# Feed-forward activations: on-chip transposes and a transposed scratch tensor replaced by a bf16 row scratch and transposing DMA loads

A Trainium2 kernel in raw Bass for eight cores, reviewed for correctness before it was run.

## The reference

~~~python
import jax, jax.numpy as jnp
from jax import lax
import numpy as np
D_MODEL = 2048
BATCH = 4
SEQ = 4096
DEPTH = 1
HEAD_DIM = 64
ATTN_WIDTH = D_MODEL // 2
CONV_WIDTH_CH = D_MODEL - ATTN_WIDTH
N_Q_HEADS = ATTN_WIDTH // HEAD_DIM
N_KV_HEADS = 4
GROUP = N_Q_HEADS // N_KV_HEADS
KV_WIDTH = N_KV_HEADS * HEAD_DIM
N_CONV_GROUPS = CONV_WIDTH_CH // HEAD_DIM
CONV_WIDTH = 3
WINDOW = 128
ROT_DIM = HEAD_DIM // 4
ROPE_THETA = 500000.0
D_FF = ((8 * D_MODEL // 3 + 255) // 256) * 256
IN_WIDTH = ATTN_WIDTH + 2 * KV_WIDTH + 3 * CONV_WIDTH_CH
SPLITS = [ATTN_WIDTH,
          ATTN_WIDTH + KV_WIDTH,
          ATTN_WIDTH + 2 * KV_WIDTH,
          ATTN_WIDTH + 2 * KV_WIDTH + CONV_WIDTH_CH,
          ATTN_WIDTH + 2 * KV_WIDTH + 2 * CONV_WIDTH_CH]
ATTN_SCALE = HEAD_DIM ** -0.5
DEEPNORM_ALPHA = (2 * DEPTH) ** 0.25
DEEPNORM_BETA = (8 * DEPTH) ** -0.25
LN_EPS = 1e-5
RMS_EPS = 1e-6
kernel_name = "hymba_conv_swa_sink_deepnorm_layer"
def _layer_norm(x, g, b):
    xf = x.astype(jnp.float32)
    mu = jnp.mean(xf, axis=-1, keepdims=True)
    var = jnp.mean(jnp.square(xf - mu), axis=-1, keepdims=True)
    y = (xf - mu) * lax.rsqrt(var + LN_EPS)
    return (y * g.astype(jnp.float32) + b.astype(jnp.float32)).astype(x.dtype)
def _rms_norm(x, g):
    xf = x.astype(jnp.float32)
    y = xf * lax.rsqrt(jnp.mean(jnp.square(xf), axis=-1, keepdims=True) + RMS_EPS)
    return (y * g.astype(jnp.float32)).astype(x.dtype)
def _partial_rope(t, positions):
    inv_freq = ROPE_THETA ** (-jnp.arange(0, ROT_DIM, 2, dtype=jnp.float32) / ROT_DIM)
    ang = positions.astype(jnp.float32)[..., None] * inv_freq
    cos = jnp.cos(ang)[:, :, None, :]
    sin = jnp.sin(ang)[:, :, None, :]
    tr = t[..., :ROT_DIM].astype(jnp.float32)
    t1, t2 = tr[..., :ROT_DIM // 2], tr[..., ROT_DIM // 2:]
    rot = jnp.concatenate([t1 * cos - t2 * sin, t2 * cos + t1 * sin], axis=-1).astype(t.dtype)
    return jnp.concatenate([rot, t[..., ROT_DIM:]], axis=-1)
def _sliding_window_attention(q, k, v, sinks):
    b, s = q.shape[0], q.shape[1]
    nb = s // WINDOW
    qb = q.reshape(b, nb, WINDOW, N_KV_HEADS, GROUP, HEAD_DIM)
    kb = k.reshape(b, nb, WINDOW, N_KV_HEADS, HEAD_DIM)
    vb = v.reshape(b, nb, WINDOW, N_KV_HEADS, HEAD_DIM)
    def with_prev(t):
        prev = jnp.concatenate([jnp.zeros_like(t[:, :1]), t[:, :-1]], axis=1)
        return jnp.concatenate([prev, t], axis=2)
    kk, vv = with_prev(kb), with_prev(vb)
    scores = jnp.einsum('bnqhgd,bnkhd->bnhgqk', qb, kk,
                        preferred_element_type=jnp.float32) * ATTN_SCALE
    qi = jnp.arange(WINDOW)[:, None]
    kj = jnp.arange(2 * WINDOW)[None, :]
    rel = qi + WINDOW - kj
    band = (rel >= 0) & (rel < WINDOW)
    first_block = (jnp.arange(nb) == 0)[:, None, None]
    valid = band[None] & ~(first_block & (kj < WINDOW)[None])
    scores = jnp.where(valid[None, :, None, None], scores, -jnp.inf)
    sink_col = jnp.broadcast_to(
        sinks.astype(jnp.float32).reshape(N_KV_HEADS, GROUP)[None, None, :, :, None, None],
        scores.shape[:-1] + (1,))
    probs = jax.nn.softmax(jnp.concatenate([scores, sink_col], axis=-1), axis=-1)[..., :-1]
    out = jnp.einsum('bnhgqk,bnkhd->bnqhgd', probs.astype(v.dtype), vv)
    return out.reshape(b, s, N_Q_HEADS * HEAD_DIM)
def _short_gated_conv(c_gate, b_gate, u, conv_w):
    z = c_gate * u
    s = z.shape[1]
    zp = jnp.pad(z, ((0, 0), (CONV_WIDTH - 1, 0), (0, 0)))
    y = conv_w[0] * zp[:, 0:s] + conv_w[1] * zp[:, 1:s + 1] + conv_w[2] * zp[:, 2:s + 2]
    return b_gate * y
def setup_inputs(seed: int = 0) -> dict:
    key = jax.random.key(seed)
    ks = jax.random.split(key, 16)
    f32 = jnp.float32
    x = jax.random.normal(ks[0], (BATCH, SEQ, D_MODEL), f32)
    offset = jax.random.randint(ks[1], (BATCH, 1), 0, 1024, dtype=jnp.int32)
    positions = (offset + jnp.arange(SEQ, dtype=jnp.int32)[None, :]).astype(jnp.int32)
    w_in = jax.random.normal(ks[2], (DEPTH, D_MODEL, IN_WIDTH), f32) * D_MODEL ** -0.5
    conv_w = jax.random.normal(ks[3], (DEPTH, CONV_WIDTH, CONV_WIDTH_CH), f32) * CONV_WIDTH ** -0.5
    sinks = jax.random.normal(ks[4], (DEPTH, N_Q_HEADS), f32) * 0.5
    g_attn = 1.0 + 0.02 * jax.random.normal(ks[5], (DEPTH, ATTN_WIDTH), f32)
    g_conv = 1.0 + 0.02 * jax.random.normal(ks[6], (DEPTH, CONV_WIDTH_CH), f32)
    w_out = jax.random.normal(ks[7], (DEPTH, D_MODEL, D_MODEL), f32) * (DEEPNORM_BETA * D_MODEL ** -0.5)
    ln1_g = 1.0 + 0.02 * jax.random.normal(ks[8], (DEPTH, D_MODEL), f32)
    ln1_b = 0.02 * jax.random.normal(ks[9], (DEPTH, D_MODEL), f32)
    w_gate = jax.random.normal(ks[10], (DEPTH, D_MODEL, D_FF), f32) * D_MODEL ** -0.5
    w_up = jax.random.normal(ks[11], (DEPTH, D_MODEL, D_FF), f32) * D_MODEL ** -0.5
    w_down = jax.random.normal(ks[12], (DEPTH, D_FF, D_MODEL), f32) * (DEEPNORM_BETA * D_FF ** -0.5)
    ln2_g = 1.0 + 0.02 * jax.random.normal(ks[13], (DEPTH, D_MODEL), f32)
    ln2_b = 0.02 * jax.random.normal(ks[14], (DEPTH, D_MODEL), f32)
    return {"x": x, "positions": positions, "w_in": w_in, "conv_w": conv_w,
            "sinks": sinks, "g_attn": g_attn, "g_conv": g_conv, "w_out": w_out,
            "ln1_g": ln1_g, "ln1_b": ln1_b, "w_gate": w_gate, "w_up": w_up,
            "w_down": w_down, "ln2_g": ln2_g, "ln2_b": ln2_b}
def reference(x, positions, w_in, conv_w, sinks, g_attn, g_conv, w_out,
              ln1_g, ln1_b, w_gate, w_up, w_down, ln2_g, ln2_b):
    b, s, _ = x.shape
    h = x
    for l in range(DEPTH):
        proj = h @ w_in[l]
        q, k, v, c_gate, b_gate, u = jnp.split(proj, SPLITS, axis=-1)
        q = _partial_rope(q.reshape(b, s, N_Q_HEADS, HEAD_DIM), positions)
        k = _partial_rope(k.reshape(b, s, N_KV_HEADS, HEAD_DIM), positions)
        v = v.reshape(b, s, N_KV_HEADS, HEAD_DIM)
        attn = _sliding_window_attention(q, k, v, sinks[l])
        conv = _short_gated_conv(c_gate, b_gate, u, conv_w[l])
        mixed = jnp.concatenate([_rms_norm(attn, g_attn[l]), _rms_norm(conv, g_conv[l])], axis=-1)
        mix_out = mixed @ w_out[l]
        h = _layer_norm(DEEPNORM_ALPHA * h + mix_out, ln1_g[l], ln1_b[l])
        ffn = (jax.nn.silu(h @ w_gate[l]) * (h @ w_up[l])) @ w_down[l]
        h = _layer_norm(DEEPNORM_ALPHA * h + ffn, ln2_g[l], ln2_b[l])
    return h
~~~

## The kernel before

This version passed the check below.

~~~python
import numpy as np
import ml_dtypes
import concourse.bass as bass
import concourse.mybir as mybir
from concourse.bass_utils import run_bass_kernel_spmd
F32 = mybir.dt.float32
BF16 = mybir.dt.bfloat16
I32 = mybir.dt.int32
U8 = mybir.dt.uint8
ALU = mybir.AluOpType
AF = mybir.ActivationFunctionType
AX = mybir.AxisListType
D = 2048
DFF = 5632
NTILE = 17
TOK = NTILE * 128
ALPHA = 2.0 ** 0.25
ATTN_SCALE = 0.125
LN_EPS = 1e-5
RMS_EPS = 1e-6
TWO_PI = 6.283185307179586
C1 = 6.28125
C2 = float(np.float32(TWO_PI - C1))
C3 = float(np.float32(TWO_PI - C1 - C2))
NWS = 3
GRAN = 256
def _dsize(dt):
    return {F32: 4, BF16: 2, I32: 4, U8: 1}[dt]
class Op:
    __slots__ = ("eng", "fn", "r", "w", "dma", "inc", "seq")
    def __init__(self, eng, fn, r, w, dma):
        self.eng, self.fn, self.r, self.w, self.dma = eng, fn, r, w, dma
        self.inc = False
        self.seq = 0
class Prog:
    def __init__(self, nc):
        self.nc = nc
        self.ops = []
        self.E = {"pe": nc.tensor, "act": nc.scalar, "dve": nc.vector, "pool": nc.gpsimd, "sp": nc.sync}
    def add(self, eng, fn, r=(), w=(), dma=None):
        rk, wk = {}, {}
        for x in r:
            for k in (x.res if isinstance(x, View) else (x,)):
                rk[k] = True
                if isinstance(k, tuple) and k[0] == "ps":
                    wk[k] = True
        for x in w:
            for k in (x.res if isinstance(x, View) else (x,)):
                wk[k] = True
        self.ops.append(Op(eng, fn, tuple(rk), tuple(wk), dma))
    def emit(self, final_wait_eng="sp"):
        nc, ops = self.nc, self.ops
        n = len(ops)
        last_w, rd_eng, rd_dma = {}, {}, {}
        need = [None] * n
        for i, op in enumerate(ops):
            d = {}
            for k in op.r:
                j = last_w.get(k)
                if j is not None:
                    d[j] = True
            for k in op.w:
                j = last_w.get(k)
                if j is not None:
                    d[j] = True
                for j in rd_eng.get(k, {}).values():
                    d[j] = True
                for j in rd_dma.get(k, ()):
                    d[j] = True
            d.pop(i, None)
            for k in op.r:
                if op.dma is not None:
                    rd_dma.setdefault(k, []).append(i)
                else:
                    rd_eng.setdefault(k, {})[op.eng] = i
            for k in op.w:
                last_w[k] = i
                rd_eng[k] = {}
                rd_dma[k] = []
            lst = []
            for j in d:
                pj = ops[j]
                if pj.dma is None and pj.eng == op.eng and op.eng == "pe":
                    continue
                lst.append(j)
                if pj.dma is None:
                    pj.inc = True
            need[i] = lst
        cnt = {}
        for op in ops:
            if op.dma is not None:
                key = ("dma", op.dma)
                cnt[key] = cnt.get(key, 0) + 16
                op.seq = cnt[key]
            elif op.inc:
                cnt[op.eng] = cnt.get(op.eng, 0) + 1
                op.seq = cnt[op.eng]
        for k, v in cnt.items():
            assert v < 32000, (k, v)
        sems = {}
        def sem_of(op):
            key = ("dma", op.dma) if op.dma is not None else op.eng
            if key not in sems:
                sems[key] = nc.alloc_semaphore(f"s{len(sems)}")
            return sems[key]
        waited = {e: {} for e in self.E}
        nwait = 0
        for i, op in enumerate(ops):
            e = self.E[op.eng]
            wl = {}
            for j in need[i]:
                pj = ops[j]
                s = sem_of(pj)
                if pj.seq > wl.get(s, 0):
                    wl[s] = pj.seq
            for s, v in wl.items():
                if waited[op.eng].get(s, 0) < v:
                    e.wait_ge(s, v)
                    waited[op.eng][s] = v
                    nwait += 1
            ins = op.fn(e)
            if op.dma is not None:
                ins.then_inc(sem_of(op), 16)
            elif op.inc:
                ins.then_inc(sem_of(op), 1)
        fe = self.E[final_wait_eng]
        for key, v in cnt.items():
            if isinstance(key, tuple) and key[0] == "dma":
                fe.wait_ge(sems[key], v)
        self.stats = dict(n_ops=n, n_wait=nwait, n_sems=len(sems))
class View:
    __slots__ = ("ap", "res")
    def __init__(self, ap, res):
        self.ap, self.res = ap, res
def build():
    nc = bass.Bass("TRN2", target_bir_lowering=False)
    pr = Prog(nc)
    def din(name, shape, dt):
        return nc.dram_tensor(name, list(shape), dt, kind="ExternalInput")
    x_c = din("x_c", [TOK, D], F32)
    xT_c = din("xT_c", [NTILE, 128, 2048], F32)
    pos_c = din("pos_c", [128, NTILE], I32)
    w_qkv = din("w_qkv", [3, 128, 8192], F32)
    w_cbu = din("w_cbu", [8, 128, 6144], F32)
    w_out = din("w_out", [4, 128, 8192], F32)
    w_gu = din("w_gu", [22, 128, 8192], F32)
    w_down = din("w_down", [4, 4, 128, 5632], F32)
    cf_d = din("cf", [128, 64], F32)
    gattn_d = din("gattn", [1, 1024], F32)
    ln1g_d = din("ln1g", [1, D], F32)
    ln1b_d = din("ln1b", [1, D], F32)
    ln2g_d = din("ln2g", [1, D], F32)
    ln2b_d = din("ln2b", [1, D], F32)
    ident_d = din("ident", [128, 128], BF16)
    mask_d = din("masks", [128, 512], BF16)
    out_c = nc.dram_tensor("out_c", [2048, D], F32, kind="ExternalOutput")
    h1_d = nc.dram_tensor("h1_scr", [2048, D], F32, kind="Internal")
    h1T_d = nc.dram_tensor("h1T_scr", [4, 128, 8192], BF16, kind="Internal")
    total = int(nc.sbuf_bytes_remaining) - 64
    slab = nc.alloc_sbuf_tensor("slab", [128, total], U8)
    base = int(nc.lookup_mloc(slab).addr)
    addr = {}
    class Region:
        def __init__(self, lo, hi):
            self.o, self.hi = lo, hi
        def sb(self, name, free, dt):
            al = GRAN if free * _dsize(dt) >= 1024 else 32
            self.o = (self.o + al - 1) // al * al
            h = nc.alloc_sbuf_tensor_at(name, [128, free], dt, offset=base + self.o)
            addr[id(h)] = (self.o, _dsize(dt))
            self.o += free * _dsize(dt)
            assert self.o <= self.hi, (name, self.o, self.hi)
            return h
    R = Region(0, total)
    ident = R.sb("ident", 128, BF16)
    small = R.sb("small", 224, F32)
    wsl = [R.sb(f"w{i}", 8192, BF16) for i in range(NWS)]
    body = R.o
    A = Region(body, total)
    KT = A.sb("KT", 2 * 640, BF16)
    Vt = A.sb("Vt", 5 * 260, BF16)
    xT = A.sb("xT", 4 * 2048, BF16)
    ktok = [A.sb(f"ktok{i}", 256, BF16) for i in range(4)]
    ropeA = [A.sb(f"ropeA{i}", 128, F32) for i in range(2)]
    ropeB = [A.sb(f"ropeB{i}", 128, F32) for i in range(2)]
    gattn = A.sb("gattn", 1024, F32)
    masks = A.sb("masks", 512, BF16)
    cosT = A.sb("cosT", NTILE * 8, F32)
    snT = A.sb("snT", NTILE * 16, F32)
    zh = A.sb("zh", 16, F32)
    xhz = A.sb("xhz", 32, BF16)
    expsink = A.sb("expsink", 16, F32)
    A.o = max(A.o, body + 4 * 8192)
    wsl.append(A.sb("w3", 8192, BF16))
    qtok = [A.sb(f"qtok{i}", 1024, BF16) for i in range(4)]
    qT = A.sb("qT", 8 * 512, BF16)
    mT = A.sb("mT", 16 * 512, BF16)
    ones = A.sb("ones", 128, BF16)
    cf = A.sb("cf", 64, F32)
    junk = A.sb("junk", 512, BF16)
    lngb = A.sb("lngb", 2 * 2048, F32)
    xpA = A.sb("xpA", 2048, F32)
    at_ = lambda t: Region(addr[id(t)][0], total)
    xpQ = at_(qtok[0]).sb("xpQ", 2048, F32)
    assert addr[id(qtok[3])][0] == addr[id(qtok[0])][0] + 3 * 2048
    xpT = at_(qT).sb("xpT", 2048, F32)
    h1Ts = [at_(xpA).sb("h1Ts0", 8 * 512, BF16), Region(addr[id(mT)][0] + 8192, total).sb("h1Ts1", 8 * 512, BF16)]
    s_lo = A.o
    rows = [A.sb(f"rows{i}", 2048, F32) for i in range(4)]
    b_lo = A.o
    h1b = [A.sb(f"h1b{i}", 2048, BF16) for i in range(2)]
    xpB = at_(h1b[0]).sb("xpB", 2048, F32)
    S = Region(s_lo, b_lo)
    atok = [S.sb(f"atok{i}", 1024, F32) for i in range(2)]
    pT = [S.sb(f"pT{i}", 1024, BF16) for i in range(4)]
    mtok = [S.sb(f"mtok{i}", 1024, BF16) for i in range(2)]
    ybuf = [S.sb(f"y{i}", 512, F32) for i in range(2)]
    sq = [S.sb(f"sq{i}", 512, BF16) for i in range(2)]
    rstd_c = S.sb("rstd_c", 512, F32)
    obuf = [S.sb(f"ob{i}", 512, F32) for i in range(2)]
    S = Region(b_lo, total)
    usb = S.sb("usb", 512, F32)
    zc = [S.sb(f"zc{i}", 514, F32) for i in range(2)]
    S.o = max(S.o, b_lo + 8192)
    obuf += [S.sb(f"ob{i}", 512, F32) for i in range(2, 8)]
    s_hi = S.o
    xTh = Region(s_hi - 4096, s_hi).sb("xTh", 2048, BF16)
    P0 = Region(s_lo, b_lo)
    posi = P0.sb("posi", NTILE, I32)
    posf = P0.sb("posf", NTILE, F32)
    NA = NTILE * 8
    alo, ang, kf, rr, rc, mm_ = [P0.sb(n, NA, F32) for n in ("alo", "ang", "kf", "rr", "rc", "mm_")]
    ki = P0.sb("ki", NA, I32)
    F = Region(body, total)
    h1T = F.sb("h1T", 2 * 8192, BF16)
    assert F.o <= addr[id(wsl[3])][0]
    sg = F.sb("sg", 512, F32)
    actT = F.sb("actT", 22 * 1024, BF16)
    lngb2 = F.sb("lngb2", 2 * 2048, F32)
    rows2 = [F.sb(f"rowsf{i}", 2048, F32) for i in range(8)]
    ps = nc.alloc_psum_tensor("ps", [128, 8 * 512], F32)
    psb = ps.bitcast(BF16)
    psid = {id(ps): 4, id(psb): 2}
    cache = {}
    def V(t, off, dims, p0=0, npart=128):
        dims = [list(x) for x in dims]
        key = (id(t), off, tuple(map(tuple, dims)))
        res = cache.get(key)
        if res is None:
            starts = [off]
            for st, c in dims[:-1]:
                starts = [s + st * i for s in starts for i in range(c)]
            st, c = dims[-1]
            lo_, hi_ = min(0, st * (c - 1)), max(0, st * (c - 1))
            out = {}
            if id(t) in psid:
                z = psid[id(t)]
                for s in starts:
                    for b in range((s + lo_) * z // 2048, (s + hi_) * z // 2048 + 1):
                        out[("ps", b)] = True
            elif t is small:
                for s in starts:
                    for e_ in range(s + lo_, s + hi_ + 1):
                        out[("sm", e_)] = True
            else:
                a0, z = addr[id(t)]
                for s in starts:
                    for g in range((a0 + (s + lo_) * z) // GRAN, (a0 + (s + hi_ + 1) * z - 1) // GRAN + 1):
                        out[g] = True
            res = cache[key] = tuple(out)
        Fr = t.shape[1]
        return View(bass.AP(t, p0 * Fr + off, [[Fr, npart]] + dims), res)
    def DAP(t, off, dims):
        return bass.AP(t, off, [list(x) for x in dims])
    def PS(b, off=0, n=512):
        return V(ps, b * 512 + off, [[1, n]])
    def sm(o, n=1):
        return V(small, o, [[1, n]])
    def mm(out, lhsT, rhs, start, stop):
        pr.add("pe", lambda e: e.matmul(out.ap, lhsT=lhsT.ap, rhs=rhs.ap, start=start, stop=stop), r=[lhsT, rhs], w=[out])
    def transpose(out, in_):
        idv = V(ident, 0, [[1, 128]])
        pr.add("pe", lambda e: e.transpose(out=out.ap, in_=in_.ap, identity=idv.ap), r=[in_, idv], w=[out])
    def act(out, in_, func, scale=1.0, bias=None, accum=None):
        kw = {}
        r, w = [in_], [out]
        if isinstance(scale, View):
            r.append(scale)
            kw["scale"] = scale.ap
        elif scale != 1.0:
            kw["scale"] = scale
        if bias is not None:
            r.append(bias)
            kw["bias"] = bias.ap
        if accum is not None:
            w.append(accum)
            kw["accum_out"] = accum.ap
        pr.add("act", lambda e: e.activation(out=out.ap, in_=in_.ap, func=func, **kw), r=r, w=w)
    def acopy(out, in_):
        pr.add("act", lambda e: e.copy(out=out.ap, in_=in_.ap), r=[in_], w=[out])
    def tt(out, in0, in1, op):
        pr.add("dve", lambda e: e.tensor_tensor(out=out.ap, in0=in0.ap, in1=in1.ap, op=op), r=[in0, in1], w=[out])
    def ts(out, in0, s1, s2, op0, op1=None):
        r = [in0] + [s for s in (s1, s2) if isinstance(s, View)]
        g = lambda s: s.ap if isinstance(s, View) else s
        if op1 is None:
            pr.add("dve", lambda e: e.tensor_scalar(out=out.ap, in0=in0.ap, scalar1=g(s1), scalar2=None, op0=op0), r=r, w=[out])
        else:
            pr.add("dve", lambda e: e.tensor_scalar(out=out.ap, in0=in0.ap, scalar1=g(s1), scalar2=g(s2), op0=op0, op1=op1), r=r, w=[out])
    def stt(out, in0, s, in1, op0, op1, accum=None):
        r = [in0, in1] + ([s] if isinstance(s, View) else [])
        w = [out] + ([accum] if accum is not None else [])
        sv = s.ap if isinstance(s, View) else s
        kw = {"accum_out": accum.ap} if accum is not None else {}
        pr.add("dve", lambda e: e.scalar_tensor_tensor(out=out.ap, in0=in0.ap, scalar=sv, in1=in1.ap, op0=op0, op1=op1, **kw), r=r, w=w)
    def dcopy(out, in_):
        pr.add("dve", lambda e: e.tensor_copy(out=out.ap, in_=in_.ap), r=[in_], w=[out])
    def memset(out, val):
        pr.add("dve", lambda e: e.memset(out.ap, val), w=[out])
    def load(eng, out, src, key, r=()):
        pr.add(eng, lambda e: e.dma_start(out=out.ap, in_=src), r=r, w=[out], dma=key)
    def store(dst, in_, key, w=()):
        pr.add("sp", lambda e: e.dma_start(out=dst, in_=in_.ap), r=[in_], w=w, dma=key)
    sm_next = [0]
    def smalloc(n=1):
        o = sm_next[0]
        sm_next[0] += n
        assert sm_next[0] <= 224
        return o
    ab_seq = [(w_, i) for p in range(4) for w_, n in (("qkv", 3), ("cbu", 8), ("out", 4)) for i in ((2, 0, 1) if w_ == "qkv" and p > 0 else range(n))]
    ab_n = [0, 0]
    def ab_load():
        i = ab_n[0]
        ab_n[0] += 1
        if i >= len(ab_seq):
            return
        w_, k = ab_seq[i]
        src = {"qkv": w_qkv, "cbu": w_cbu, "out": w_out}[w_][k, :, :]
        n = 6144 if w_ == "cbu" else 8192
        s = i % 4
        parts = 4 if i < 3 else (1 if w_ == "cbu" else 2)
        for h in range(parts):
            m = n // parts
            if i == 0:
                xload(h + 1)
            load("pool", V(wsl[s], h * m, [[1, m]]), src[:, h * m:(h + 1) * m], ("w", s, h))
        if i == 2:
            xload(0)
    def ab_take():
        i = ab_n[1]
        ab_n[1] += 1
        return i % 4
    ws_i = [0]
    def wload(src, n, behind=()):
        s = ws_i[0] % NWS
        ws_i[0] += 1
        load("pool", V(wsl[s], 0, [[1, n]]), src, ("w", s, 0), r=behind)
        return s
    def xload(tile):
        if tile == 0:
            load("pool", V(xTh, 0, [[1, 2048]]), xT_c[0, :, :], ("xTh",))
        else:
            i = (tile - 1) % 4
            load("pool", V(xT, i * 2048, [[1, 2048]]), xT_c[tile, :, :], ("xT", i))
    full = lambda t, n: V(t, 0, [[1, n]])
    load("sp", full(posi, NTILE), pos_c.ap(), ("c", "posi"))
    load("sp", full(cf, 64), cf_d.ap(), ("c", "cf"))
    load("sp", full(ident, 128), ident_d.ap(), ("c", "ident"))
    load("sp", full(masks, 512), mask_d.ap(), ("c", "masks"))
    for _ in range(4):
        ab_load()
    memset(full(ones, 128), 1.0)
    memset(V(Vt, 64, [[65, 20]]), 1.0)
    EPS_RMS, EPS_LN = sm(smalloc()), sm(smalloc())
    memset(EPS_RMS, RMS_EPS)
    memset(EPS_LN, LN_EPS)
    a1 = lambda t: full(t, NA)
    dcopy(full(posf, NTILE), full(posi, NTILE))
    bcp = V(posf, 0, [[1, NTILE], [0, 8]])
    tt(V(ang, 0, [[8, NTILE], [1, 8]]), bcp, V(cf, 0, [[0, NTILE], [1, 8]]), ALU.mult)
    tt(V(alo, 0, [[8, NTILE], [1, 8]]), bcp, V(cf, 8, [[0, NTILE], [1, 8]]), ALU.mult)
    ts(a1(kf), a1(ang), 1.0 / TWO_PI, None, ALU.mult)
    dcopy(a1(ki), a1(kf))
    dcopy(a1(kf), a1(ki))
    stt(a1(rr), a1(kf), -C1, a1(ang), ALU.mult, ALU.add)
    stt(a1(rr), a1(kf), -C2, a1(rr), ALU.mult, ALU.add)
    stt(a1(rr), a1(kf), -C3, a1(rr), ALU.mult, ALU.add)
    tt(a1(rr), a1(rr), a1(alo), ALU.add)
    def wrap(t):
        ts(a1(mm_), a1(t), float(np.pi), -TWO_PI, ALU.is_gt, ALU.mult)
        tt(a1(t), a1(t), a1(mm_), ALU.add)
        ts(a1(mm_), a1(t), -float(np.pi), TWO_PI, ALU.is_lt, ALU.mult)
        tt(a1(t), a1(t), a1(mm_), ALU.add)
        ts(a1(t), a1(t), 3.1415925, -3.1415925, ALU.min, ALU.max)
    wrap(rr)
    ts(a1(rc), a1(rr), float(np.pi / 2), None, ALU.add)
    wrap(rc)
    sin_hi = V(snT, 8, [[16, NTILE], [1, 8]])
    act(sin_hi, V(rr, 0, [[8, NTILE], [1, 8]]), AF.Sin)
    act(a1(cosT), a1(rc), AF.Sin)
    pr.add("act", lambda e: e.mul(out=V(snT, 0, [[16, NTILE], [1, 8]]).ap, in_=sin_hi.ap, mul=-1.0), r=[sin_hi], w=[V(snT, 0, [[16, NTILE], [1, 8]])])
    act(full(expsink, 16), V(cf, 48, [[1, 16]]), AF.Exp)
    def ln_stats(o):
        def s1():
            pr.add("dve", lambda e: e.tensor_reduce(out=V(small, o + 8, [[1, 2]]).ap, in_=V(small, o, [[4, 2], [1, 4]]).ap, op=ALU.add, axis=AX.X), r=[sm(o, 8)], w=[sm(o + 8, 2)])
            ts(sm(o + 10), sm(o + 8), -1.0 / D, None, ALU.mult)
            tt(sm(o + 11), sm(o + 10), sm(o + 10), ALU.mult)
            stt(sm(o + 11), sm(o + 9), 1.0 / D, sm(o + 11), ALU.mult, ALU.subtract)
            act(sm(o + 12), sm(o + 11), AF.Ln, bias=EPS_LN)
            act(sm(o + 13), sm(o + 12), AF.Exp, scale=-0.5)
        return s1
    def ln_apply(row, o, gb, half=None):
        lo, n = (0, 2048) if half is None else (half * 1024, 1024)
        def s2():
            rv = V(row, lo, [[1, n]])
            stt(rv, rv, sm(o + 10), V(gb, lo, [[1, n]]), ALU.add, ALU.mult)
            stt(rv, rv, sm(o + 13), V(gb, 2048 + lo, [[1, n]]), ALU.mult, ALU.add)
        return s2
    ln1_o = [smalloc(14) for _ in range(4)]
    att_o = smalloc(2 * 8 + 4 * 3)
    def ln1_tail(p, t, banks):
        hb = h1b[t % 2]
        def cast():
            store(h1_d[(4 * p + t) * 128:(4 * p + t + 1) * 128, :], full(rows[t], 2048), ("h1", t), w=[("dh1", 4 * p + t)])
            acopy(full(hb, 2048), full(rows[t], 2048))
        def tr():
            b0, b1 = (nb8(), nb8()) if p == 3 else banks
            for c in range(16):
                b = b0 if c < 8 else b1
                transpose(V(psb, b * 1024 + (c % 8) * 128, [[1, 128]]), V(hb, c * 128, [[1, 128]]))
            acopy(V(h1Ts[0], t * 128, [[512, 8], [1, 128]]), V(psb, b0 * 1024, [[128, 8], [1, 128]]))
            dcopy(V(h1Ts[1], t * 128, [[512, 8], [1, 128]]), V(psb, b1 * 1024, [[128, 8], [1, 128]]))
            if t == 3:
                for h in range(2):
                    store(h1T_d[p, :, h * 4096:(h + 1) * 4096], full(h1Ts[h], 4096), ("h1Ts", h), w=[("dh1T", p, h)])
        return cast, tr
    bank = [0]
    def nb8():
        b = bank[0] % 8
        bank[0] += 1
        return b
    def h1T_load(b_):
        for th in range(2):
            load("sp", V(h1T, th * 8192, [[1, 8192]]), h1T_d[2 * b_ + th, :, :], ("h1T", th), r=[("dh1T", 2 * b_ + th, 0), ("dh1T", 2 * b_ + th, 1)])
    bg = {}
    def run_bg(point):
        for f in bg.pop(point, ()):
            f()
    wq = {}
    for p in range(4):
        tiles = ([0] if p == 0 else []) + [1 + 4 * p + i for i in range(4)]
        rot = [4, 5, 6, 7] if p > 0 else [0, 1, 2, 3, 4, 5, 6, 7]
        ri = [0]
        def nb():
            b = rot[ri[0] % len(rot)]
            ri[0] += 1
            return b
        def xcol(tile, c):
            if tile == 0:
                return V(xTh, c * 128, [[1, 128]])
            return V(xT, ((tile - 1) % 4) * 2048 + c * 128, [[1, 128]])
        def rope(b, tile, nh, dst, dst_dims, i):
            if nh == 8:
                hd = [[64, 8]]
                bc = lambda t_, o_, inner: V(t_, o_, [[0, 8]] + inner)
                tmp = lambda t_: V(t_, 0, [[16, 8], [1, 16]])
                tmp3 = lambda t_: V(t_, 0, [[16, 8], [8, 2], [1, 8]])
            else:
                hd = [[64, 4]]
                bc = lambda t_, o_, inner: V(t_, o_, [[0, 4]] + inner)
                tmp = lambda t_: V(t_, 0, [[16, 4], [1, 16]])
                tmp3 = lambda t_: V(t_, 0, [[16, 4], [8, 2], [1, 8]])
            tt(tmp3(ropeA[i]), V(ps, b * 512, hd + [[8, 2], [1, 8]]), bc(cosT, tile * 8, [[0, 2], [1, 8]]), ALU.mult)
            tt(tmp3(ropeB[i]), V(ps, b * 512 + 8, hd + [[-8, 2], [1, 8]]), bc(snT, tile * 16, [[8, 2], [1, 8]]), ALU.mult)
            tt(V(dst[0], dst[1], dst_dims), tmp(ropeA[i]) if nh == 8 else V(ropeA[i], 0, [[32, 2], [16, 2], [1, 16]]),
               tmp(ropeB[i]) if nh == 8 else V(ropeB[i], 0, [[32, 2], [16, 2], [1, 16]]), ALU.add)
        def qkv_mm(cg, tile, b, quarters):
            for qu in quarters:
                for c in range(4 * qu, 4 * qu + 4):
                    mm(PS(b), xcol(tile, c), V(wsl[wq[cg]], c * 512, [[1, 512]]), c == 0, c == 15)
        def qkv_group(cg, tile, b=None):
            if b is None:
                b = nb()
                qkv_mm(cg, tile, b, range(4))
            i = (tile + cg) % 2
            tl = (tile - 1) % 4
            if cg < 2:
                q = qtok[tl]
                acopy(V(q, cg * 64 + 16, [[128, 8], [1, 48]]), V(ps, b * 512 + 16, [[64, 8], [1, 48]]))
                rope(b, tile, 8, (q, cg * 64), [[128, 8], [1, 16]], i)
            else:
                kt = ktok[tl]
                acopy(V(kt, 16, [[64, 2], [128, 2], [1, 48]]), V(ps, b * 512 + 16, [[128, 2], [64, 2], [1, 48]]))
                acopy(V(Vt, tile % 5 * 260, [[65, 4], [1, 64]]), V(ps, b * 512 + 256, [[64, 4], [1, 64]]))
                rope(b, tile, 4, (kt, 0), [[64, 2], [128, 2], [1, 16]], i)
        def k_tr(tile, b=None):
            tl = (tile - 1) % 4
            b = nb() if b is None else b
            for c in range(2):
                transpose(V(psb, b * 1024 + c * 128, [[1, 128]]), V(ktok[tl], c * 128, [[1, 128]]))
            dcopy(V(KT, tile % 5 * 128, [[640, 2], [1, 128]]), V(psb, b * 1024, [[128, 2], [1, 128]]))
        def q_tr(tile, b=None):
            tl = (tile - 1) % 4
            b = nb() if b is None else b
            for j in range(8):
                transpose(V(psb, b * 1024 + j * 128, [[1, 128]]), V(qtok[tl], j * 128, [[1, 128]]))
            acopy(V(qT, tl * 128, [[512, 8], [1, 128]]), V(psb, b * 1024, [[128, 8], [1, 128]]))
        def att_scores(a):
            t, c = a // 2, a % 2
            gp = 4 * p + t
            mko = 256 if (p == 0 and t == 0) else 0
            for ci, tile in ((0, gp), (1, gp + 1)):
                for kk in range(2):
                    mm(PS(2 * kk + ci), V(KT, c * 640 + tile % 5 * 128, [[1, 128]], p0=64 * kk, npart=64),
                       V(qT, 4 * c * 512 + t * 128, [[512, 4], [1, 128]], p0=64 * kk, npart=64), True, True)
            for kk in range(2):
                buf = pT[(2 * a + kk) % 4]
                act(full(buf, 1024), V(ps, 2 * kk * 512, [[1, 1024]]), AF.Exp, scale=ATTN_SCALE)
                pr_v = V(buf, 0, [[512, 2], [128, 4], [1, 128]])
                tt(pr_v, pr_v, V(masks, mko, [[128, 2], [0, 4], [1, 128]]), ALU.mult)
        def att_pv(a):
            t, c = a // 2, a % 2
            gp = 4 * p + t
            for kk in range(2):
                kv = c + 2 * kk
                buf = pT[(2 * a + kk) % 4]
                for g in range(4):
                    for ci, tile in ((0, gp), (1, gp + 1)):
                        mm(PS(2 * kk, g * 65, 65), V(buf, ci * 512 + g * 128, [[1, 128]]), V(Vt, tile % 5 * 260 + kv * 65, [[1, 65]]), ci == 0, ci == 1)
            at = atok[t % 2]
            so = att_o + 16 + (t % 4) * 3
            for kk in range(2):
                kv = c + 2 * kk
                do = att_o + 8 * kk
                tt(sm(do, 4), V(ps, 2 * kk * 512 + 64, [[65, 4]]), V(expsink, 4 * kv, [[1, 4]]), ALU.add)
                pr.add("dve", lambda e, do=do: e.reciprocal(out=sm(do + 4, 4).ap, in_=sm(do, 4).ap), r=[sm(do, 4)], w=[sm(do + 4, 4)])
                tt(V(at, kv * 256, [[64, 4], [1, 64]]), V(ps, 2 * kk * 512, [[65, 4], [1, 64]]), V(small, do + 4, [[1, 4], [0, 64]]), ALU.mult)
            sqv = V(at, c * 256, [[512, 2], [1, 256]])
            act(V(junk, 0, [[256, 2], [1, 256]]), sqv, AF.Square, accum=sm(so + c))
        def att_norm(t):
            so = att_o + 16 + (t % 4) * 3
            tt(sm(so + 2), sm(so), sm(so + 1), ALU.add)
            act(sm(so + 2), sm(so + 2), AF.Ln, scale=1.0 / 1024.0, bias=EPS_RMS)
            act(sm(so + 2), sm(so + 2), AF.Exp, scale=-0.5)
            stt(full(mtok[t % 2], 1024), full(atok[t % 2], 1024), sm(so + 2), full(gattn, 1024), ALU.mult, ALU.mult)
        def att_mt(t):
            for j in range(8):
                transpose(V(psb, 3 * 1024 + j * 128, [[1, 128]]), V(mtok[t % 2], j * 128, [[1, 128]]))
            acopy(V(mT, t * 128, [[512, 8], [1, 128]]), V(psb, 3 * 1024, [[128, 8], [1, 128]]))
        def conv_mm(s, g, b, cs=range(16)):
            for c in cs:
                mm(PS(b), V(wsl[s], c * 384 + g * 128, [[1, 128]]), V(xT, c * 128, [[2048, 4], [1, 128]]), c == 0, c == 15)
        def conv_halo(s):
            for g, off in ((0, 0), (2, 2)):
                for c in range(16):
                    mm(PS(1, off, 2), V(wsl[s], c * 384 + g * 128, [[1, 128]]), V(xhz, c * 2, [[1, 2]]), c == 0, c == 15)
        qn = [0]
        def q_step(cg, tile):
            qkv_group(cg, tile)
            run_bg(qn[0])
            qn[0] += 1
        own = tiles[-4:]
        if p == 0:
            for cg in range(3):
                wq[cg] = ab_take()
                bk = [4 * (cg % 2) + i for i in range(4)]
                for n_ in range(4):
                    for i, tile in enumerate(own):
                        if cg > 0:
                            qkv_mm(cg, tile, bk[i], [n_])
                        elif i <= n_:
                            qkv_mm(cg, tile, bk[i], range(n_ + 1) if i == n_ else [n_])
                        if n_ == 3:
                            qkv_group(cg, tile, bk[i])
                if cg < 2:
                    ab_load()
            q_tr(own[0], 4)
            dcopy(V(xhz, 0, [[2, 16], [1, 2]]), V(xTh, 126, [[128, 16], [1, 2]]))
            for i in range(4):
                k_tr(own[i], (5, 6, 7, 5)[i])
            qkv_mm(2, 0, 4, range(4))
            qkv_group(2, 0, 4)
            q_tr(own[1], 6)
            k_tr(0, 7)
            att_scores(0)
        else:
            wq[2] = ab_take()
            for i, tile in enumerate(tiles):
                q_step(2, tile)
                if i >= 2:
                    k_tr(tiles[i - 2])
            ab_load()
            wq[0] = ab_take()
            q_step(0, own[0])
            k_tr(own[2])
            q_step(0, own[1])
            k_tr(own[3])
            for tile in own[2:]:
                q_step(0, tile)
            ab_load()
            wq[1] = ab_take()
            q_step(1, own[0])
            q_step(1, own[1])
            q_tr(own[0])
            q_step(1, own[2])
            q_tr(own[1])
            att_scores(0)
            q_step(1, own[3])
        ab_load()
        att_pv(0)
        q_tr(own[2], 6)
        if p == 0:
            behind = [V(wsl[0], 6144, [[1, 2048]])]
            load("sp", full(gattn, 1024), DAP(gattn_d, 0, [[0, 128], [1, 1024]]), ("c", "gattn"), r=behind)
        def xpl(dt):
            dst, key = ((xpA, 0), (xpQ, 1), (xpT, 2), (xpB, 3))[dt]
            r0 = (1 + 4 * p) * 128
            load("sp", V(dst, 0, [[512, 4], [1, 512]]), DAP(x_c, r0 * D + dt * 512, [[D, 128], [128 * D, 4], [1, 512]]), ("xp", key))
        BS = 7
        for u in range(8):
            s = ab_take()
            zs = u % 2
            a = u + 1
            if 0 < u < 7:
                att_scores(a)
            if u == 0:
                conv_mm(s, 0, 4, range(8))
                att_scores(a)
                conv_mm(s, 0, 4, range(8, 16))
            else:
                conv_mm(s, 0, 4)
            if u == 0:
                q_tr_late = own[3]
                b_save = rot
                tl = (q_tr_late - 1) % 4
                for j in range(8):
                    transpose(V(psb, 7 * 1024 + j * 128, [[1, 128]]), V(qtok[tl], j * 128, [[1, 128]]))
                acopy(V(qT, tl * 128, [[512, 8], [1, 128]]), V(psb, 7 * 1024, [[128, 8], [1, 128]]))
            conv_mm(s, 2, 5)
            if p == 0:
                conv_halo(s)
            acopy(full(usb, 512), PS(5))
            if p == 0:
                o_uh = att_o
                uh = V(rstd_c, 2 * u, [[1, 2]])
                acopy(uh, PS(1, 2, 2))
                tt(V(zc[zs], 0, [[1, 2]]), PS(1, 0, 2), uh, ALU.mult)
            else:
                dcopy(V(zc[zs], 0, [[1, 2]]), V(zh, 2 * u, [[1, 2]]))
            if u == 1:
                xpl(1)
                xpl(0)
            elif u == 3 and p == 0:
                load("sp", V(lngb, 0, [[1, 2048]]), DAP(ln1g_d, 0, [[0, 128], [1, D]]), ("lng", 0))
                load("sp", V(lngb, 2048, [[1, 2048]]), DAP(ln1b_d, 0, [[0, 128], [1, D]]), ("lng", 1))
            elif u == 7:
                xpl(2)
            if 0 < u < 7:
                att_pv(a)
            if u in (1, 3, 5, 7):
                att_mt(u // 2)
            if u >= 1:
                mm(PS(BS), full(ones, 128), full(sq[(u - 1) % 2], 512), u == 1, False)
            tt(V(zc[zs], 2, [[1, 512]]), PS(4), full(usb, 512), ALU.mult)
            act(full(ybuf[zs], 512), V(zc[zs], 2, [[1, 512]]), AF.Copy, scale=V(cf, 16 + 3 * u + 2, [[1, 1]]))
            dcopy(V(zh, 2 * u, [[1, 2]]), V(zc[zs], 512, [[1, 2]]))
            stt(full(ybuf[zs], 512), V(zc[zs], 1, [[1, 512]]), V(cf, 16 + 3 * u + 1, [[1, 1]]), full(ybuf[zs], 512), ALU.mult, ALU.add)
            stt(full(ybuf[zs], 512), V(zc[zs], 0, [[1, 512]]), V(cf, 16 + 3 * u, [[1, 1]]), full(ybuf[zs], 512), ALU.mult, ALU.add)
            if 1 < a < 8 and a % 2 == 1:
                att_norm(a // 2)
            if u == 0:
                conv_mm(s, 1, 6, range(8))
                att_pv(a)
                conv_mm(s, 1, 6, range(8, 16))
                att_norm(0)
            else:
                conv_mm(s, 1, 6)
            ab_load()
            ob = full(obuf[u], 512)
            tt(ob, PS(6), full(ybuf[zs], 512), ALU.mult)
            act(full(sq[zs], 512), ob, AF.Square)
        if p < 3:
            for i in range(4):
                xload(1 + 4 * (p + 1) + i)
        xpl(3)
        if p == 3:
            h1T_load(0)
        wo = [ab_take() for _ in range(4)]
        def og(dt, t, b, lo):
            for c in range(8 * lo, 8 * lo + 8):
                mm(PS(b), V(mT, c * 512 + t * 128, [[1, 128]]), V(wsl[wo[dt]], c * 512, [[1, 512]]), c == 0, c == 15)
        order = [(dt, t) for dt in range(4) for t in range(4)]
        lead = {}
        for k in range(5):
            lead[k] = k
            og(order[k][0], order[k][1], k, 0)
            if k == 0:
                mm(PS(BS), full(ones, 128), full(sq[1], 512), False, True)
        act(full(rstd_c, 512), PS(BS), AF.Ln, scale=1.0 / 1024.0, bias=EPS_RMS)
        act(full(rstd_c, 512), full(rstd_c, 512), AF.Exp, scale=-0.5)
        for j in range(8):
            stt(V(mT, (8 + j) * 512, [[1, 512]]), full(obuf[j], 512), V(cf, 40 + j, [[1, 1]]), full(rstd_c, 512), ALU.mult, ALU.mult)
        def o_evac(k, b):
            dt, t = order[k]
            o = ln1_o[t]
            rv = V(rows[t], dt * 512, [[1, 512]])
            stt(rv, V((xpA, xpQ, xpT, xpB)[dt], t * 512, [[1, 512]]), ALPHA, PS(b), ALU.mult, ALU.add, accum=sm(o + dt))
            act(full(junk, 512), rv, AF.Square, accum=sm(o + 4 + dt))
        bseq = [5, 6, 7, 0, 1, 2, 3, 4]
        for k, (dt, t) in enumerate(order):
            if k < 5:
                b = k
            else:
                b = bseq[(k - 5) % 8]
                og(dt, t, b, 0)
            og(dt, t, b, 1)
            if t == 3:
                ab_load()
            o_evac(k, b)
            if k >= 13:
                ln_stats(ln1_o[k - 13])()
        ln_stats(ln1_o[3])()
        bg = {}
        for t in range(4):
            cast, tr = ln1_tail(p, t, ((0, 1), (2, 3))[t % 2])
            bg.setdefault(2 * t, []).append(ln_apply(rows[t], ln1_o[t], lngb, 0))
            bg.setdefault(2 * t + 1, []).append(ln_apply(rows[t], ln1_o[t], lngb, 1))
            bg.setdefault(2 * t + 2, []).append(cast)
            bg.setdefault(2 * t + 4, []).append(tr)
    ln2_o = [smalloc(14) for _ in range(8)]
    load_seq = []
    gu_behind = {1: [V(h1T, 0, [[1, 8192]])], 2: [V(h1T, 8192, [[1, 8192]])]}
    for b_ in range(2):
        for hf in range(2):
            load_seq += [("gu", hf * 11 + i) for i in range(11)]
            load_seq += [("dn", hf * 2 + pc, dt) for dt in range(3 if b_ + hf == 2 else 4) for pc in range(2)]
    lpos = [0]
    slot_of = {}
    def ensure(n):
        while lpos[0] < min(n, len(load_seq)):
            k = load_seq[lpos[0]]
            if k[0] == "gu":
                slot_of[lpos[0]] = wload(w_gu[k[1], :, :], 8192, gu_behind.get(lpos[0], ()))
            else:
                slot_of[lpos[0]] = wload(w_down[k[1], k[2], :, :], 5632)
            lpos[0] += 1
    use = [0]
    def take():
        i = use[0]
        use[0] += 1
        ensure(i + NWS)
        return slot_of[i]
    todo = []
    gn = [0]
    def ln2_half(t, h):
        ln_apply(rows2[t], ln2_o[t], lngb2, h)()
        store(out_c[(8 + t) * 128:(9 + t) * 128, h * 1024:(h + 1) * 1024], V(rows2[t], h * 1024, [[1, 1024]]), ("outh", t, h))
    def ln2_full(b_, t):
        def f1():
            ln_stats(ln2_o[t])()
            ln_apply(rows2[t], ln2_o[t], lngb2)()
            r0 = (8 * b_ + t) * 128
            store(out_c[r0:r0 + 128, :], full(rows2[t], 2048), ("out", t))
        return f1
    def rows_load(b_, t):
        r0 = (8 * b_ + t) * 128
        load("sp", full(rows2[t], 2048), h1_d[r0:r0 + 128, :], ("rows2", t), r=[("dh1", 8 * b_ + t)])
    for b_ in range(2):
        for hf in range(2):
            for fp in range(11):
                s = take()
                for i in range(2):
                    f = 2 * fp + i
                    for th in range(2):
                        bg_, bu_ = nb8(), nb8()
                        for gi, bb in ((0, bg_), (1, bu_)):
                            for c in range(16):
                                mm(PS(bb), V(wsl[s], c * 512 + gi * 256 + i * 128, [[1, 128]]), V(h1T, th * 8192 + c * 512, [[1, 512]]), c == 0, c == 15)
                        act(full(sg, 512), PS(bg_), AF.Silu)
                        tt(V(actT, f * 1024 + th * 512, [[1, 512]]), PS(bu_), full(sg, 512), ALU.mult)
                        if b_ == 0 and hf == 0:
                            run_bg(gn[0])
                        gn[0] += 1
                    if b_ == 0 and hf == 0 and f == 6:
                        load("sp", V(lngb2, 0, [[1, 2048]]), DAP(ln2g_d, 0, [[0, 128], [1, D]]), ("lng2", 0))
                        load("sp", V(lngb2, 2048, [[1, 2048]]), DAP(ln2b_d, 0, [[0, 128], [1, D]]), ("lng2", 1))
                        for t in range(8):
                            rows_load(0, t)
                    if b_ == 1 and hf == 0 and f >= 1 and todo:
                        t = todo.pop(0)
                        ln2_full(0, t)()
                        if t >= 2:
                            rows_load(1, t - 2)
                        if t == 7:
                            rows_load(1, 6)
                            rows_load(1, 7)
            if hf == 1 and b_ == 0:
                h1T_load(1)
            final = b_ == 1 and hf == 1
            def dn(b, w, w0, pc, t):
                for k in range(11):
                    mm(PS(b), V(actT, (pc * 11 + k) * 1024 + t * 128, [[1, 128]]), V(w, w0 + k * 512, [[1, 512]]), pc == 0 and k == 0, pc == 1 and k == 10)
            def d_evac(b, dt, t):
                rv = V(rows2[t], dt * 512, [[1, 512]])
                if hf == 0:
                    stt(rv, rv, ALPHA, PS(b), ALU.mult, ALU.add)
                else:
                    stt(rv, rv, 1.0, PS(b), ALU.mult, ALU.add, accum=sm(ln2_o[t] + dt))
                    act(full(sg, 512), rv, AF.Square, accum=sm(ln2_o[t] + 4 + dt))
            for dt in range(2 if final else 4):
                bks = [nb8() for _ in range(8)]
                for pc in range(2):
                    s = take()
                    for t in range(8):
                        dn(bks[t], wsl[s], 0, pc, t)
                        if pc == 1:
                            d_evac(bks[t], dt, t)
                if final and dt == 0:
                    for pc in range(2):
                        load("pool", V(h1T, pc * 8192, [[1, 5632]]), w_down[2 + pc, 3, :, :], ("wl", pc))
            if final:
                s0, s1 = take(), take()
                for t in range(8):
                    for dt, ws_ in ((2, ((wsl[s0], 0), (wsl[s1], 0))), (3, ((h1T, 0), (h1T, 8192)))):
                        b = nb8()
                        for pc in range(2):
                            dn(b, ws_[pc][0], ws_[pc][1], pc, t)
                        d_evac(b, dt, t)
                    ln_stats(ln2_o[t])()
                    ln2_half(t, 0)
                    ln2_half(t, 1)
            if hf == 1 and b_ == 0:
                todo = list(range(8))
    pr.emit()
    return nc, pr
def _host_consts():
    bf = ml_dtypes.bfloat16
    ident = np.eye(128, dtype=np.float32).astype(bf)
    k = np.arange(128)[:, None]
    q = np.arange(128)[None, :]
    maskp = (k > q).astype(np.float32).astype(bf)
    maskc = (k <= q).astype(np.float32).astype(bf)
    inv64 = 500000.0 ** (-np.arange(0, 16, 2, dtype=np.float64) / 16.0)
    hi = inv64.astype(np.float32)
    lo = (inv64 - hi.astype(np.float64)).astype(np.float32)
    invf = np.broadcast_to(np.concatenate([hi, lo])[None, :], (128, 16)).copy()
    return ident, maskp, maskc, invf
_CACHE = {}
def make_in_maps(x, positions, w_in, conv_w, sinks, g_attn, g_conv, w_out, ln1_g, ln1_b, w_gate, w_up, w_down, ln2_g, ln2_b, cores=range(8)):
    ident, maskp, maskc, invf = _host_consts()
    f = lambda a: np.ascontiguousarray(np.asarray(a, dtype=np.float32))
    x = np.asarray(x)
    positions = np.asarray(positions)
    wi = np.asarray(w_in[0], np.float32)
    qkv = f(wi[:, :1536].reshape(16, 128, 3, 512).transpose(2, 1, 0, 3)).reshape(3, 128, 8192)
    cbu = f(wi[:, 1536:].reshape(16, 128, 3, 8, 128).transpose(3, 1, 0, 2, 4)).reshape(8, 128, 6144)
    wo = f(np.asarray(w_out[0]).reshape(16, 128, 4, 512).transpose(2, 1, 0, 3)).reshape(4, 128, 8192)
    gu = np.stack([np.asarray(w_gate[0]).reshape(16, 128, 22, 256), np.asarray(w_up[0]).reshape(16, 128, 22, 256)], axis=0)
    gu = f(gu.transpose(3, 2, 1, 0, 4)).reshape(22, 128, 8192)
    wd = f(np.asarray(w_down[0]).reshape(4, 11, 128, 4, 512).transpose(0, 3, 2, 1, 4)).reshape(4, 4, 128, 5632)
    shared = {
        "w_qkv": qkv, "w_cbu": cbu, "w_out": wo, "w_gu": gu, "w_down": wd,
        "cf": f(np.concatenate([invf, np.asarray(conv_w[0], np.float32).reshape(3, 8, 128).transpose(2, 1, 0).reshape(128, 24),
                                np.asarray(g_conv[0], np.float32).reshape(8, 128).T,
                                np.broadcast_to(np.asarray(sinks[0], np.float32)[None, :], (128, 16))], axis=1)),
        "gattn": f(g_attn[0]).reshape(1, 1024),
        "ln1g": f(ln1_g[0]).reshape(1, D), "ln1b": f(ln1_b[0]).reshape(1, D), "ln2g": f(ln2_g[0]).reshape(1, D), "ln2b": f(ln2_b[0]).reshape(1, D),
        "ident": ident,
    }
    maps = []
    for core in cores:
        b, half = core // 2, core % 2
        s0 = half * 2048
        xc = np.zeros((TOK, D), np.float32)
        pc = np.zeros((TOK,), np.int32)
        xc[128:] = x[b, s0:s0 + 2048]
        pc[128:] = positions[b, s0:s0 + 2048]
        if half == 1:
            xc[:128] = x[b, s0 - 128:s0]
            pc[:128] = positions[b, s0 - 128:s0]
        m = dict(shared)
        m["x_c"] = xc
        m["xT_c"] = np.ascontiguousarray(xc.reshape(NTILE, 128, 16, 128).transpose(0, 3, 2, 1)).reshape(NTILE, 128, 2048)
        m["pos_c"] = np.ascontiguousarray(pc.reshape(NTILE, 128).T)
        m["masks"] = np.concatenate([maskp, maskc, maskp if half == 1 else np.zeros_like(maskp), maskc], axis=1)
        maps.append(m)
    return maps
def kernel(**inputs):
    if "nc" not in _CACHE:
        _CACHE["nc"] = build()[0]
    nc = _CACHE["nc"]
    maps = make_in_maps(**inputs)
    res = run_bass_kernel_spmd(nc, maps, core_ids=list(range(8)))
    out = np.empty((4, 4096, D), np.float32)
    for core in range(8):
        b, half = core // 2, core % 2
        out[b, half * 2048:(half + 1) * 2048] = np.asarray(res.results[core]["out_c"])
    return out
~~~

## The change

The change takes the transposition of the first layer-norm output off TensorE. Each normalised tile is cast to bf16 and stored row-major in `h1b_scr`. `h1T_load` then fills the feed-forward operand `h1T` with transposing DMAs on the SP queue, one per 128-column chunk and token half. This removes sixteen transposes and two PSUM evacuations per tile, along with the `h1Ts` staging buffers.

~~~diff
--- before.py
+++ after.py
@@ -154,9 +154,9 @@
     ident_d = din("ident", [128, 128], BF16)
     mask_d = din("masks", [128, 512], BF16)
     out_c = nc.dram_tensor("out_c", [2048, D], F32, kind="ExternalOutput")
     h1_d = nc.dram_tensor("h1_scr", [2048, D], F32, kind="Internal")
-    h1T_d = nc.dram_tensor("h1T_scr", [4, 128, 8192], BF16, kind="Internal")
+    h1b_d = nc.dram_tensor("h1b_scr", [2048, D], BF16, kind="Internal")
     total = int(nc.sbuf_bytes_remaining) - 64
     slab = nc.alloc_sbuf_tensor("slab", [128, total], U8)
     base = int(nc.lookup_mloc(slab).addr)
     addr = {}
@@ -203,9 +203,8 @@
     at_ = lambda t: Region(addr[id(t)][0], total)
     xpQ = at_(qtok[0]).sb("xpQ", 2048, F32)
     assert addr[id(qtok[3])][0] == addr[id(qtok[0])][0] + 3 * 2048
     xpT = at_(qT).sb("xpT", 2048, F32)
-    h1Ts = [at_(xpA).sb("h1Ts0", 8 * 512, BF16), Region(addr[id(mT)][0] + 8192, total).sb("h1Ts1", 8 * 512, BF16)]
     s_lo = A.o
     rows = [A.sb(f"rows{i}", 2048, F32) for i in range(4)]
     b_lo = A.o
     h1b = [A.sb(f"h1b{i}", 2048, BF16) for i in range(2)]
@@ -417,32 +416,28 @@
             stt(rv, rv, sm(o + 13), V(gb, 2048 + lo, [[1, n]]), ALU.mult, ALU.add)
         return s2
     ln1_o = [smalloc(14) for _ in range(4)]
     att_o = smalloc(2 * 8 + 4 * 3)
-    def ln1_tail(p, t, banks):
+    def ln1_tail(p, t):
         hb = h1b[t % 2]
+        r0 = (4 * p + t) * 128
         def cast():
-            store(h1_d[(4 * p + t) * 128:(4 * p + t + 1) * 128, :], full(rows[t], 2048), ("h1", t), w=[("dh1", 4 * p + t)])
+            store(h1_d[r0:r0 + 128, :], full(rows[t], 2048), ("h1", t), w=[("dh1", 4 * p + t)])
             acopy(full(hb, 2048), full(rows[t], 2048))
-        def tr():
-            b0, b1 = (nb8(), nb8()) if p == 3 else banks
-            for c in range(16):
-                b = b0 if c < 8 else b1
-                transpose(V(psb, b * 1024 + (c % 8) * 128, [[1, 128]]), V(hb, c * 128, [[1, 128]]))
-            acopy(V(h1Ts[0], t * 128, [[512, 8], [1, 128]]), V(psb, b0 * 1024, [[128, 8], [1, 128]]))
-            dcopy(V(h1Ts[1], t * 128, [[512, 8], [1, 128]]), V(psb, b1 * 1024, [[128, 8], [1, 128]]))
-            if t == 3:
-                for h in range(2):
-                    store(h1T_d[p, :, h * 4096:(h + 1) * 4096], full(h1Ts[h], 4096), ("h1Ts", h), w=[("dh1T", p, h)])
-        return cast, tr
+            store(h1b_d[r0:r0 + 128, :], full(hb, 2048), ("h1b", t % 2), w=[("dh1b", 4 * p + t)])
+        return cast
     bank = [0]
     def nb8():
         b = bank[0] % 8
         bank[0] += 1
         return b
     def h1T_load(b_):
         for th in range(2):
-            load("sp", V(h1T, th * 8192, [[1, 8192]]), h1T_d[2 * b_ + th, :, :], ("h1T", th), r=[("dh1T", 2 * b_ + th, 0), ("dh1T", 2 * b_ + th, 1)])
+            k = 2 * b_ + th
+            for c in range(16):
+                out = V(h1T, th * 8192 + c * 512, [[1, 512]])
+                src = DAP(h1b_d, k * 512 * D + c * 128, [[D, 512], [1, 128]])
+                pr.add("sp", lambda e, out=out, src=src: e.dma_start_transpose(out=out.ap, in_=src), r=[("dh1b", 4 * k + i) for i in range(4)], w=[out], dma=("h1T", th))
     bg = {}
     def run_bg(point):
         for f in bg.pop(point, ()):
             f()
@@ -721,13 +716,12 @@
                 ln_stats(ln1_o[k - 13])()
         ln_stats(ln1_o[3])()
         bg = {}
         for t in range(4):
-            cast, tr = ln1_tail(p, t, ((0, 1), (2, 3))[t % 2])
+            cast = ln1_tail(p, t)
             bg.setdefault(2 * t, []).append(ln_apply(rows[t], ln1_o[t], lngb, 0))
             bg.setdefault(2 * t + 1, []).append(ln_apply(rows[t], ln1_o[t], lngb, 1))
             bg.setdefault(2 * t + 2, []).append(cast)
-            bg.setdefault(2 * t + 4, []).append(tr)
     ln2_o = [smalloc(14) for _ in range(8)]
     load_seq = []
     gu_behind = {1: [V(h1T, 0, [[1, 8192]])], 2: [V(h1T, 8192, [[1, 8192]])]}
     for b_ in range(2):
~~~

## The check

The check is the build for the chip, then a run in the instruction-level simulator with its race detector on. The run must end, and the outputs must be finite and agree with the reference within bounds. The ways it can end:

A. it passes
B. a data race: two accesses to the same memory (SBUF, PSUM or DRAM) that nothing orders, a PSUM bank conflict among them
C. a semaphore race: a wait that different increments can meet, or an increment or clear that is not ordered with a wait and can change what the wait sees
D. deadlock or hang: instructions wait on each other for ever, whether the build finds the cycle, the simulator stops, or the run times out
E. NaN or inf turns up in an output or on the way
F. wrong values: finite, but they differ from the reference by more than the check allows
G. a read of memory that was never written or still holds another tile's data, or an access out of bounds
H. the build refuses the kernel: no space, an operand or instruction that the hardware rules do not allow, or a check of the builder such as low-precision accumulation
I. the chip stops the program with an error

## The review, before the run

**Layout of `h1T`.** The source `DAP(h1b_d, k * 512 * D + c * 128, [[D, 512], [1, 128]])` is 512 tokens by 128 features. The destination is `V(h1T, th * 8192 + c * 512, [[1, 512]])`, which is 128 partitions by 512 tokens. Element (d, token) lands where the old `h1T_d` load put it, and the gate and up matmuls read the same offsets. Safe.

**Transpose rules.** The dtype is bf16 and the destination is SBUF. Both dimensions are multiples of 16, and destination offsets step by 1024 bytes. All transposes come from SP, so only one transposing stream exists. The remaining build risk is whether `dma_start_transpose` accepts a 512-row source.

**`h1b` buffers and `h1b_d`.** `acopy` writes `hb` and the store reads it with key `("h1b", t % 2)`. Tile t+2's `acopy` waits for tile t's store through `rd_dma`, and its own store waits for that `acopy`. Two stores therefore never share a semaphore in flight. Between phases, the writes of `usb`, `zc` and `xpB` over the same granules continue the chain.

**DRAM ordering.** Each transpose lists `("dh1b", 4 * k + i)` for four tiles, and the stores write those keys. For `h1T_load(0)` at p == 3, tiles 0 to 7 were stored during phases 1 and 2. Casts run at points 2, 4, 6 and 8, and later phases have twelve `q_step` points. Phase 3's casts run in the first gate/up half, long before `h1T_load(1)`. Safe.

**SBUF reuse.** `h1T` overlays `KT`, `Vt`, `xT` and others, and granule tracking inserts the waits. `rows2` loads follow point 13, after the last cast. Dropping `h1Ts` removes an alias and creates none.

**PSUM.** Removing the transposes only shifts the `nb8` rotation. Every new group still starts with `start`, and evacuations remain tracked by bank.

**Deadlock.** Every dependency points backwards in one program list and each engine issues in that order, so no cycle can form.

**Semaphore of the transposes.** This place deserves the least trust. All sixteen loads of a half carry `dma=("h1T", th)`, so they share one semaphore. `emit` numbers them 16, 32, …, 256 for the first fill and 272, …, 512 for the second.

Nothing orders one transpose of a half after another. Their destinations are disjoint: `h1T` starts on a 256-byte granule and each chunk covers exactly four granules, so no write-after-write edge exists. Their shared DRAM reads create no edge either. SP issues all sixteen without waiting for any earlier one to land.

The consumer is `mm(PS(bb), V(wsl[s], …), V(h1T, th * 8192 + c * 512, [[1, 512]]), …)`. The matmul on chunk c depends on that chunk's DMA alone, so `wait_ge` gets 16·(c+1). The first matmul waits for 16 while up to 256 increments may be arriving.

A DMA's 16 is a sum of per-engine completions. Eight from chunk 0 and eight from chunk 1 also reach 16, with half of chunk 0 missing. The Trainium skill, in "DMA: Bandwidth & Descriptors", warns about this case and asks for one semaphore per in-flight slot; it also says issue on one queue does not order completion.

`gu_behind` does wait for the full 256, because it reads a whole half. That wait is on Pool and guards weight loads 1 and 2. The first weight slot has no `behind`, so PE gets no full wait before its first chunk.

The old code put one DMA on each `("h1T", th)`. Elsewhere the kernel separates loads and stores that fly together: `("w", s, h)`, `("xp", key)`, `("lng", 0)`, `("outh", t, h)`. Only the new loop breaks that rule. If the simulator accepted queue order as completion order, the kernel would pass. Otherwise the detector should report an ambiguous wait, or possibly a data race on `h1T`.

**Numerics.** The same bf16 rounding of the same rows feeds the same matmuls. No new source of NaN appears.

Chances: A 15%, B 8%, C 62%, D 2%, E 1%, F 2%, G 1%, H 8%, I 1%.

Forecast: C

## The result

The version failed with a semaphore race.

~~~text
SemaphoreRace: PE (I-8436) waits for semaphore $139 s39 >= 16, which can be met by SP (I-7946) (incremented it to 16) and also by SP (I-7971) (incremented it to 256): on hardware the wait may pass after either.
~~~

## The repair

A later version passed the same check. Against the failing version:

~~~diff
--- before.py
+++ after.py
@@ -436,7 +436,7 @@
             for c in range(16):
                 out = V(h1T, th * 8192 + c * 512, [[1, 512]])
                 src = DAP(h1b_d, k * 512 * D + c * 128, [[D, 512], [1, 128]])
-                pr.add("sp", lambda e, out=out, src=src: e.dma_start_transpose(out=out.ap, in_=src), r=[("dh1b", 4 * k + i) for i in range(4)], w=[out], dma=("h1T", th))
+                pr.add("sp", lambda e, out=out, src=src: e.dma_start_transpose(out=out.ap, in_=src), r=[("dh1b", 4 * k + i) for i in range(4)], w=[out], dma=("h1T", th, c))
     bg = {}
     def run_bg(point):
         for f in bg.pop(point, ()):
~~~

## Why

**The fault.** It sits in the new loop of `h1T_load`. Sixteen transposing loads per half are added with `dma=("h1T", th)`, and `sem_of` makes one semaphore per key, so all sixteen raise the same one. `emit` adds 16 per DMA in program order: for the first fill, chunk c has `seq` 16·(c+1), from 16 for chunk 0 to 256 for chunk 15.

**Nothing orders these sixteen among themselves.** `emit` makes dependencies only from shared keys.

- Each destination, `V(h1T, th * 8192 + c * 512, [[1, 512]])`, is 1024 bytes, which is four whole granules of `GRAN = 256`. No two chunks share a key, so there is no write-after-write edge.
- The reads of `("dh1b", 4 * k + i)` are shared, but a read after a read makes no edge.

SP therefore issues the sixteen without waiting for any of them to land.

**The consumer.** The gate matmul on chunk c reads only that chunk of `h1T`, so on this semaphore it waits for that chunk's `seq`. For chunk 0 that is 16. `emit` means "chunk 0 has landed" by this number, but a semaphore holds only a sum, and increments from the other fifteen loads can supply it.

**The message.** It says the same in numbers. PE's wait for `s39 >= 16` can be met by I-7946, which takes the count to 16, and by I-7971, which takes it to 256. Since 16 loads of 16 make 256, these two are the first and last load of one half's first fill. By the same arithmetic the waits for 32 to 240 are ambiguous too. Only 256 is safe in the first fill, because it needs every increment.

The full wait made through `gu_behind` belongs to the Pool queue and guards weight loads 1 and 2. The matmuls on the first weight slot do not depend on those loads.

**The replaced version** loaded each half with one DMA on `("h1T", th)`, so its count could stand for one transfer. The change kept the key and multiplied the transfers.

**The repair.** One line changes: the key becomes `("h1T", th, c)`. That gives 32 semaphores in place of two, each with one load per fill and values 16 and then 32.

The second fill of a chunk writes the same granules as the first. `emit` thus finds the earlier DMA as `last_w` together with its PE readers, and SP waits before issuing again. At most one load per semaphore is in flight, and a wait for 16 or 32 can be met only by the load it names. This cures the order itself and does not merely quiet the checker: PE now waits for the bytes it reads.

The rest of the change has no part in the fault. The `h1b_scr` stores, the shorter `ln1_tail`, the removed TensorE transposes and `h1Ts` buffers, and the 512-row source are the same in the passing version.

**Not settled.** The message does not name the half behind `s39`, but `sem_of` numbers semaphores in order of first use, and 39 keys come before `("h1T", 0)`, so it is half 0. Half 1 has waits of the same form, and no message about them was printed. The runs do not show whether a data race on `h1T` would have been reported next, or whether the simulator's values would have been wrong.

## On a chip

Yes, it could do harm: PE could pass the wait for 16 before chunk 0 has landed and multiply stale bytes left by earlier tenants of that SBUF, giving wrong values without an error. This rests on the Trainium skill, "DMA: Bandwidth & Descriptors", which says that DMAs on one queue need not complete in order and reports stale reads on trn2 when two in flight shared a semaphore. This kernel was not run on a chip.

## The review in hindsight

The forecast was right. The step that decided it was "Nothing orders one transpose of a half after another", which was closed from the granule arithmetic and the absence of an edge between reads, and then joined to the consumer's wait for 16·(c+1) against up to 256. The message shows exactly that pair, 16 and 256.

Checking `gu_behind` also mattered. It does wait for the full count, and the review showed that it does so on Pool and leaves the first weight slot unguarded, so it could not excuse the PE wait.

Two doubts left open in the review are now settled. The checker does not take queue order as completion order, and the build accepts the 512-row transposing source. No real flaw stands out.

## What to carry to other kernels

When one DMA is split into several, look again at its semaphore: a count that named one transfer becomes a sum that any of the pieces can raise. For every partial wait, ask whether other DMAs in flight can supply the same number. Give each in-flight transfer its own semaphore, or wait for the total of all of them, and in either case check that no later DMA that raises that semaphore is issued before the counted ones have landed. A framework that numbers increments in program order proves nothing about the order in which DMAs finish.
